# A change to a kernel

A Trainium2 kernel in raw Bass for eight cores. Each change is traced through the code before it is run; then its result is given, and at the end why.

## The inputs

From the reference program:

~~~python
D_MODEL = 1024
BATCH = 8
SEQ = 8192
DEPTH = 2
ATTN_WIDTH = D_MODEL // 2
HGRN_WIDTH = D_MODEL - ATTN_WIDTH
HEAD_DIM = 64
N_ATTN_HEADS = ATTN_WIDTH // HEAD_DIM
HGRN_EXPAND = 128
N_HGRN_HEADS = HGRN_WIDTH // HGRN_EXPAND
HGRN_HEAD_DIM = HGRN_WIDTH // N_HGRN_HEADS
DILATED_CONFIGS = ((128, 1), (512, 4), (2048, 16))
ATTN_BLOCK = 128
ROPE_THETA = 500000.0
ROPE_DIM = HEAD_DIM // 4
HGRN_CHUNK = 64
D_FF = 2816
FFN_RES_WEIGHT = 0.5
DEEPNORM_ALPHA = (2 * DEPTH) ** 0.25
DEEPNORM_BETA = (8 * DEPTH) ** -0.25
LN_EPS = 1e-5
RMS_EPS = 1e-6
N_SUBLAYERS = 3
IN_SPLITS = [int(s) for s in np.cumsum([ATTN_WIDTH] * 3 + [HGRN_WIDTH] * 3)]
IN_COLS = 3 * ATTN_WIDTH + 4 * HGRN_WIDTH
kernel_name = 'hybrid_dilated_attn_hgrn2_macaron'
def setup_inputs(seed: int = 0) -> dict:
    key = jax.random.key(seed)
    ks = jax.random.split(key, 16)
    nrm = jax.random.normal
    x = nrm(ks[0], (BATCH, SEQ, D_MODEL), jnp.float32)
    c = nrm(ks[1], (BATCH, D_MODEL), jnp.float32)
    positions = jnp.broadcast_to(jnp.arange(SEQ, dtype=jnp.int32)[None, :], (BATCH, SEQ))
    ln_g = 1.0 + 0.02 * nrm(ks[2], (DEPTH, N_SUBLAYERS, D_MODEL), jnp.float32)
    ln_b = 0.02 * nrm(ks[3], (DEPTH, N_SUBLAYERS, D_MODEL), jnp.float32)
    ada_w = nrm(ks[4], (DEPTH, D_MODEL, N_SUBLAYERS * 3 * D_MODEL), jnp.float32) * (0.1 * D_MODEL ** -0.5)
    ada_b = 0.02 * nrm(ks[5], (DEPTH, N_SUBLAYERS * 3 * D_MODEL), jnp.float32)
    ffn1_w_in = nrm(ks[6], (DEPTH, D_MODEL, 2 * D_FF), jnp.float32) * D_MODEL ** -0.5
    ffn1_w_out = nrm(ks[7], (DEPTH, D_FF, D_MODEL), jnp.float32) * (D_FF ** -0.5 * DEEPNORM_BETA)
    ffn2_w_in = nrm(ks[8], (DEPTH, D_MODEL, 2 * D_FF), jnp.float32) * D_MODEL ** -0.5
    ffn2_w_out = nrm(ks[9], (DEPTH, D_FF, D_MODEL), jnp.float32) * (D_FF ** -0.5 * DEEPNORM_BETA)
    mix_w_in = nrm(ks[10], (DEPTH, D_MODEL, IN_COLS), jnp.float32) * D_MODEL ** -0.5
    mix_w_out = nrm(ks[11], (DEPTH, D_MODEL, D_MODEL), jnp.float32) * (D_MODEL ** -0.5 * DEEPNORM_BETA)
    hgrn_norm_w = 1.0 + 0.02 * nrm(ks[12], (DEPTH, HGRN_WIDTH), jnp.float32)
    hgrn_lb_logits = 0.5 * nrm(ks[13], (DEPTH, HGRN_WIDTH), jnp.float32)
    return {'x': x, 'c': c, 'positions': positions, 'ln_g': ln_g, 'ln_b': ln_b,
            'ada_w': ada_w, 'ada_b': ada_b,
            'ffn1_w_in': ffn1_w_in, 'ffn1_w_out': ffn1_w_out,
            'ffn2_w_in': ffn2_w_in, 'ffn2_w_out': ffn2_w_out,
            'mix_w_in': mix_w_in, 'mix_w_out': mix_w_out,
            'hgrn_norm_w': hgrn_norm_w, 'hgrn_lb_logits': hgrn_lb_logits}
~~~

## The kernel

This version passes the check below. Parts that the changes do not touch are left out, as marked.

~~~python
import math
from contextlib import ExitStack
import numpy as np
import concourse.bass as bass
import concourse.mybir as mybir
from concourse.bass_utils import run_bass_kernel_spmd
F32 = mybir.dt.float32
BF16 = mybir.dt.bfloat16
I32 = mybir.dt.int32
AF = mybir.ActivationFunctionType
ALU = mybir.AluOpType
D = 1024
NCH = 8
DEPTH = 2
DFF = 2816
NHC = DFF // 128
# ... lines 17 to 22 left out
V_LNG = 144
V_LNB = 192
V_C = 240
V_NW = 248
V_LB = 256
NVEC = 264
# ... lines 29 to 33 left out
class Tracker:
    def __init__(self, nc, es):
        self.nc = nc
        self.es = es
        self.sems = {}
        self.cnt = {}
        self.seen = {}
        self.engs = {"pe": nc.tensor, "act": nc.scalar, "dve": nc.vector, "pool": nc.gpsimd, "sp": nc.sync}
        for n in self.engs:
            self.sems[n] = es.enter_context(nc.semaphore("s_" + n))
            self.cnt[n] = 0
# ... lines 45 to 50 stand in the diff
            self.alias[name] = key
            if key not in self.dsems:
                self.dsems[key] = [self.es.enter_context(self.nc.semaphore("d_" + key)), 0]
# ... lines 54 to 57 left out
    def wait(self, en, tok):
        if tok is None:
            return
        if isinstance(tok, list):
            for t in tok:
                self.wait(en, t)
            return
        key, sem, val = tok
        if self.seen[en].get(key, 0) >= val:
            return
# ... lines 68 to 73 stand in the diff
        inst.then_inc(self.sems[en], 1)
        return ("e_" + en, self.sems[en], self.cnt[en])
    def last(self, en):
        if self.cnt[en] == 0:
            return None
        return ("e_" + en, self.sems[en], self.cnt[en])
    def dma(self, en, deps, dname, out, in_):
        self.wait(en, deps)
        d = self.dsem(dname, en == "pool")
        self.engs[en].dma_start(out=out, in_=in_).then_inc(d[0], 16)
# ... lines 84 to 89 left out
    def barrier(self):
        toks = self.all_tokens()
        for en in self.engs:
            self.wait(en, toks)
        self.alias = {}
class Buf:
    def __init__(self, t):
        self.t = t
        self.w = {}
        self.r = {}
def _deps(reads, writes, deps, en=None):
# ... lines 101 to 117 left out
def opb(tr, en, reads, writes, fn, deps=None):
    tok = tr.op(en, _deps(reads, writes, deps, en), fn)
    _mark(tok, reads, writes)
    return tok
def dmab(tr, en, dname, reads, writes, out, in_, deps=None):
    tok = tr.dma(en, _deps(reads, writes, deps), dname, out, in_)
    _mark(tok, reads, writes)
    return tok
# ... lines 126 to 133 left out
def weave(gb, nb, ga, na):
    done = 0
    for i in range(nb):
        next(gb)
        while ga is not None and done * nb < (i + 1) * na:
            next(ga)
            done += 1
    for g in (ga, gb):
        if g is not None:
            for _ in g:
                pass
class Builder:
    def __init__(self, S, layers=DEPTH, debug_outs=(), stop_after=None):
        self.S = S
        self.layers = layers
        self.debug_outs = debug_outs
        self.stop_after = stop_after
    def sb(self, es, name, shape, dt):
        self.uid = getattr(self, "uid", 0) + 1
        return es.enter_context(self.nc.sbuf_tensor("sb%d_%s" % (self.uid, name), shape, dt))
    def ps(self, es, name, shape, dt=F32):
        self.uid = getattr(self, "uid", 0) + 1
        return es.enter_context(self.nc.psum_tensor("ps%d_%s" % (self.uid, name), shape, dt))
    def build(self):
        S = self.S
# ... lines 159 to 170 left out
        self.w_mix_in = dt_("mix_w_in", [DEPTH, D, IN_COLS], F32, kind="ExternalInput").ap()
        self.w_mix_out = dt_("mix_w_out", [DEPTH, D, D], F32, kind="ExternalInput").ap()
        self.out = dt_("out", [S, D], F32, kind="ExternalOutput").ap()
        def scratch(name, shape, dt):
            kind = "ExternalOutput" if name in self.debug_outs else "Internal"
            return dt_(name, shape, dt, kind=kind).ap()
        self.xT = [scratch("xT0", [D, S], F32), scratch("xT1", [D, S], F32)]
# ... lines 178 to 183 stand in the diff
            self.tr = Tracker(nc, es)
            self.setup(es)
            self.run_phases()
            self.tr.barrier()
        return nc
    def setup(self, es):
        nc, tr = self.nc, self.tr
# ... lines 191 to 197 left out
        self.vecs = self.sb(es, "vecs", [128, NVEC], F32)
        self.ada = self.sb(es, "ada", [128, DEPTH * 72], F32)
        self.msc = self.sb(es, "msc", [128, DEPTH * 72], F32)
# ... lines 201 to 206 stand in the diff
        t0 = tr.dma("sp", None, "setup_c", cst[:], self.consts_in)
        tok = tr.op("dve", t0, lambda e: e.tensor_copy(out=self.ident_f[:], in_=cst[:, 0:128]))
        tokb = tr.op("dve", tok, lambda e: e.tensor_copy(out=self.ident_b[:], in_=cst[:, 0:128]))
# ... lines 210 to 218 left out
        with ExitStack() as es2:
            vraw = self.sb(es2, "vraw", [128, 3, 128], F32)
            pst = self.ps(es2, "pst", [128, 512], F32)
# ... lines 222 to 233 left out
            tv = tr.op("dve", tp, lambda e: e.tensor_copy(out=self.vecs[:], in_=pst[:, 0:NVEC]))
# ... lines 235 to 252 left out
            ta = tr.op("dve", [tm, tv], lambda e: e.tensor_tensor(
                out=self.ada[:, 0:n], in0=psa[:, 0:n], in1=self.vecs[:, V_ADAB:V_ADAB + n], op=ALU.add))
            tlast = ta
            for l in range(self.layers):
                for sub in range(3):
                    base = l * 72 + sub * 24
                    rw = 1.0 if sub == 1 else 0.5
                    t1 = tr.op("dve", ta, lambda e: e.tensor_copy(out=self.msc[:, base:base + 8], in_=self.ada[:, base:base + 8]))
                    t2 = tr.op("dve", ta, lambda e: e.tensor_scalar(
                        out=self.msc[:, base + 8:base + 16], in0=self.ada[:, base + 8:base + 16],
                        scalar1=1.0, scalar2=None, op0=ALU.add))
# ... lines 264 to 275 stand in the diff
        d = self.nc.dram_tensor("dbg_" + name, list(shape), dt, kind="ExternalOutput").ap()
        self.tr.dma("sp", self.tr.all_tokens(), "dbg", d, ap)
    def epsc(self, eps):
# ... lines 279 to 298 left out
    def transpose_in(self):
        nc, tr, S = self.nc, self.tr, self.S
        with ExitStack() as es:
# ... lines 302 to 308 left out
            for it in range(S // 512):
# ... lines 310 to 313 left out
                for c in range(NCH):
# ... lines 315 to 320 left out
                    eng = "act" if c % 2 == 0 else "dve"
# ... lines 322 to 333 left out
        nc, tr, S = self.nc, self.tr, self.S
# ... lines 335 to 369 left out
    def rope_setup(self):
        nc, tr, S = self.nc, self.tr, self.S
        CW = min(2048, S)
        PI = math.pi
        with ExitStack() as es:
# ... lines 375 to 378 left out
            cK = Buf(None)
# ... lines 380 to 382 left out
            for i in range(S // CW):
# ... lines 384 to 388 left out
                C1 = 6.28125
                C2 = 2 * PI - C1
# ... lines 391 to 410 left out
            t4 = tr.op("dve", t3, lambda e: e.tensor_scalar(
                out=self.oml[:], in0=self.lbv[:], scalar1=-1.0, scalar2=1.0, op0=ALU.mult, op1=ALU.add))
            t5 = tr.op("dve", t3, lambda e: e.tensor_scalar(
                out=self.omn[:], in0=self.lbv[:], scalar1=-1.0, scalar2=None, op0=ALU.add))
            self.lb_tok = [t3, t4, t5]
            tr.barrier()
    def attn(self, l):
# ... lines 418 to 423 stand in the diff
            cK = Buf(None)
            cK.w = {t[0]: t for t in self.const_tok}
            wq = [B("a_wq%d" % k, [128, 1792], BF16) for k in range(NCH)]
            ht = [B("a_ht%d" % i, [128, NCH, 512], BF16) for i in range(4)]
            hv = B("a_hv", [128, NCH, 512], BF16)
# ... lines 429 to 440 left out
            acc = [B("a_ac%d" % h, [128, 2048], F32) for h in range(2)]
            rD = [B("a_rD%d" % i, [128, 512], F32) for i in range(2)]
            ao = B("a_ao", [128, 2048], BF16)
            pp = [P("a_pp%d" % i, [128, 512]) for i in range(2)]
            pss = [P("a_ps%d" % i, [128, 2, 512]) for i in range(2)]
            pn = [P("a_pn%d" % i, [128, 512]) for i in range(2)]
# ... lines 447 to 453 left out
            def load_h(s_, jl):
                t0 = s_ * 2048 + jl * 512
                dmab(tr, "sp", "a_lh%d" % jl, [], [ht[jl]], ht[jl].t[:],
                     self.hT[:, t0:t0 + 512].rearrange("(k p) t -> p k t", p=128))
# ... lines 458 to 466 left out
            def pre(n):
                s_, jl = divmod(n, 4)
# ... lines 469 to 593 left out
            def phaseB(i_):
# ... lines 595 to 659 left out
                def pv(o, blks, pt, has, first):
                    for h in range(2):
                        nd = pn[h]
                        for x, b in enumerate(blks):
# ... lines 664 to 670 left out
                            for cp in cps:
                                vb, vap = vsrc(o, b, cp)
# ... lines 673 to 680 left out
                def norm(T):
                    cols = slice(T * 512, (T + 1) * 512)
                    rd = rD[nxt("rD", 2)]
                    for h in range(2):
                        num = slice(h * 64, (h + 1) * 64)
                        den = slice((1 - h) * 64, (2 - h) * 64)
                        opb(tr, "act", [acc[h]], [rd], lambda e: e.activation(
                            out=rd.t[num, :].rearrange("p (r m) -> p r m", r=16), in_=quarter(acc[h], T)[den], func=AF.Ln))
# ... lines 689 to 695 stand in the diff
                if i_ == 0:
                    ld16(0, 0)
                    ld16(0, 1)
                ctx = scores(*units[0])
                for ui, (o, blks) in enumerate(units):
# ... lines 701 to 716 left out
                    nctx = scores(*units[ui + 1]) if ui + 1 < NU else None
                    yield
# ... lines 719 to 727 stand in the diff
                            av = quarter(acc[h], T)
                            opb(tr, "dve", [pn[h]], [acc[h]], lambda e: e.tensor_tensor(
                                out=av, in0=pn[h].t[:].rearrange("p (r m) -> p r m", r=16), in1=av, op=ALU.add))
                        norm(T)
                    ctx = nctx
                    yield
# ... lines 734 to 748 left out
            for n in range(4):
                for _ in pre(n):
                    pass
            for _ in phaseA(0):
                pass
            for i_ in range(NIT):
# ... lines 755 to 768 stand in the diff
        nwc = lambda h: self.vecs[:, V_NW + l * 4 + h:V_NW + l * 4 + h + 1]
        with ExitStack() as es:
            B = lambda name, shape, dt: Buf(self.sb(es, name, shape, dt))
            P = lambda name, shape, dt=F32: Buf(self.ps(es, name, shape, dt))
            cK = Buf(None)
            cK.w = {t[0]: t for t in self.const_tok + self.lb_tok + self.setup_tok}
            wh = [B("h_w%d" % i, [128, NCH, 512], BF16) for i in range(4)]
            wo = [B("h_wo%d" % i, [128, 2, D], BF16) for i in range(4)]
            ht = [B("h_ht%d" % i, [128, NCH, T], BF16) for i in range(2)]
            qs = [B("h_q%d" % h, [128, T], F32) for h in range(4)]
# ... lines 779 to 784 left out
            SG = [[B("h_SG%d%d" % (h, i), [128, T], BF16) for i in range(2)] for h in range(4)]
            VV = [[B("h_VV%d%d" % (c, i), [128, 512], BF16) for i in range(2)] for c in range(4)]
            sm = B("h_sm", [128, 4, 8], F32)
            ex = [B("h_ex%d" % i, [128, 4, 8], F32) for i in range(2)]
            W = B("h_W", [128, 512], F32)
# ... lines 790 to 796 stand in the diff
            ma = [B("h_ma%d" % i, [128, 4, T], BF16) for i in range(2)]
            xt = [[B("h_x%d%d" % (i, c), [128, T], F32) for c in range(NCH)] for i in range(2)]
            zb = [B("h_zb%d" % i, [128, T], BF16) for i in range(2)]
            zq = [B("h_zq%d" % i, [128, T], BF16) for i in range(2)]
            mean = B("h_mean", [128, T], F32)
            rstd = B("h_rstd", [128, T], F32)
            msq = rstd
# ... lines 804 to 807 left out
            psA = P("h_pA", [128, 512])
            psO = P("h_pO", [128, 512])
            psS = P("h_pS", [128, 512])
            psy = P("h_py", [128, 512])
            pst = [P("h_pt%d" % i, [128, 512]) for i in range(2)]
            cnt = {}
            def nxt(k, n):
# ... lines 815 to 821 stand in the diff
                    t = tr.dtok("h_w%d%d" % (g, hf))
                    wh[g].w[t[0]] = t
            for i in (2, 3, 0, 1):
                dmab(tr, "pool", "h_wo%d" % i, [], [wo[i]], wo[i].t[:],
# ... lines 826 to 835 left out
            def load_h(j):
                if j < NT:
                    b = j % 2
                    dmab(tr, "sp", "h_lh%d" % b, [], [ht[b]], ht[b].t[:],
                         self.hT[:, j * T:(j + 1) * T].rearrange("(k p) t -> p k t", p=128))
# ... lines 841 to 853 left out
            def proj(j, g, h):
                pq = pp[nxt("pp", 2)]
# ... lines 856 to 861 left out
            def a_f(j, h):
                pf = proj(j, 1, h)
                opb(tr, "act", [pf], [kg[h]], lambda e: e.activation(out=kg[h].t[:], in_=pf.t[:], func=AF.Sigmoid))
            def a_qg(j, i):
                h, w = divmod(i, 2)
                dst = SG[h][j % 2] if w else qs[h]
                pq = proj(j, 3 if w else 0, h)
                opb(tr, "act", [pq], [dst], lambda e: e.activation(out=dst.t[:], in_=pq.t[:], func=AF.Silu))
            def a_v(j, blk):
                pv = pp[nxt("pp", 2)]
                hb = ht[j % 2]
                for kc in range(NCH):
                    opb(tr, "pe", [wh[2], hb], [pv], lambda e: e.matmul(
# ... lines 875 to 881 stand in the diff
                        out=bb[h].t[:], in_=kg[h].t[:], func=AF.Ln, bias=lbc(h), scale=omc(h)))
                    opb(tr, "pool", [cK], [kg[h]], lambda e: e.tensor_scalar(
                        out=kg[h].t[:], in0=kg[h].t[:], scalar1=omn(h), scalar2=omc(h), op0=ALU.mult, op1=ALU.add))
            def a_scan(h):
                opb(tr, "dve", [rmask], [bb[h]], lambda e: e.tensor_tensor_scan(
                    out=bb[h].t[:], data0=rmask.t[:], data1=bb[h].t[:], initial=0.0, op0=ALU.mult, op1=ALU.add))
                b3 = bb[h].t[:].rearrange("p (n t) -> p n t", t=64)
                opb(tr, "dve", [bb[h]], [sm], lambda e: e.tensor_copy(out=sm.t[:, h, :].unsqueeze(2), in_=b3[:, :, 63:64]))
                b4 = bb[h].t[:].rearrange("p (n z t) -> p n z t", z=2, t=64)
                opb(tr, "dve", [sm], [bb[h]], lambda e: e.tensor_tensor(
                    out=b4[:, :, 0, :], in0=b4[:, :, 0, :],
                    in1=sm.t[:, h, :].rearrange("p (n z) -> p n z", z=2)[:, :, 0:1].to_broadcast([128, 4, 64]), op=ALU.subtract))
# ... lines 894 to 896 left out
            def a_exp(h):
                e = e1[h % 2]
                opb(tr, "act", [bb[h]], [e], lambda g: g.activation(out=e.t[:], in_=bb[h].t[:], func=AF.Exp))
                opb(tr, "act", [], [bb[h]], lambda g: g.activation(out=bb[h].t[:], in_=bb[h].t[:], func=AF.Exp, scale=-1.0))
                opb(tr, "pool", [qs[h], e], [QT[h]], lambda g: g.tensor_tensor(
                    out=QT[h].t[:], in0=qs[h].t[:], in1=e.t[:], op=ALU.mult))
# ... lines 903 to 909 stand in the diff
                        o = (h % 2) * 512 + c * 128
                        opb(tr, "pe", [KT[h], cK], [pq], lambda e: e.transpose(
                            pT[:, o:o + 128], KT[h].t[:, c * 128:(c + 1) * 128], self.ident_b[:]))
                opb(tr, "dve", [pq], [KK[h2]], lambda e: e.tensor_copy(
                    out=KK[h2].t[:], in_=pT[:, 0:1024].rearrange("p (k n) -> p k n", k=8)))
            def b_A(ch):
                c0 = ch * 128
# ... lines 917 to 939 left out
            def b_PS(j, ch):
                vb = VV[ch][j % 2]
# ... lines 942 to 950 left out
            def b_O(j, ch, am, sb):
                c0 = ch * 128
                vb = VV[ch][j % 2]
                for h in range(4):
                    hs = slice(h * 128, (h + 1) * 128)
                    opb(tr, "pe", [vb, am], [psO], lambda e: e.matmul(
# ... lines 957 to 981 stand in the diff
                for i, m in enumerate((0, 1, 2, 3, 4, 5, 6, 7)):
                    s_ = mat if m < 4 else mgt
                    opb(tr, "pe", [wo[m // 2], s_], [psy], lambda e: e.matmul(
                        psy.t[:], lhsT=wo[m // 2].t[:, m % 2, dc * 128:(dc + 1) * 128], rhs=s_.t[:, m % 4, :],
                        start=(i == 0), stop=(i == 7)))
                opb(tr, "dve", [psy, cK], [x], lambda e: e.scalar_tensor_tensor(
# ... lines 988 to 1050 stand in the diff
                            b_PS(p, ch)
                            sb_n = b_U(p, ch + 1) if ch < 3 else None
# ... lines 1053 to 1093 stand in the diff
        T = 512
        NT = S // T
        which = 0 if sub == 0 else 1
        base = l * 72 + sub * 24
        sh = lambda c: self.msc[:, base + c:base + c + 1]
        sc = lambda c: self.msc[:, base + 8 + c:base + 9 + c]
        gf = lambda c: self.msc[:, base + 16 + c:base + 17 + c]
        nb_ = l * 72 + (sub + 1) * 24
        sh2 = lambda c: self.msc[:, nb_ + c:nb_ + c + 1]
# ... lines 1103 to 1108 stand in the diff
            cK = Buf(None)
            cK.w = {t[0]: t for t in self.const_tok + self.setup_tok}
            w_in = self.sb(es, "w_in", [128, NCH, 2 * DFF], BF16)
            w_out = self.sb(es, "w_out", [128, NHC, D], BF16)
            wA = [Buf(w_in) for _ in range(NHC // 2)]
            wB = [Buf(w_out) for _ in range(NHC // 2)]
# ... lines 1115 to 1129 stand in the diff
            py = [P("f_py%d" % i, [128, 512]) for i in range(2)]
            pst = [P("f_ps%d" % i, [128, 512]) for i in range(2)]
            cnt = {}
            def nxt(k, n):
# ... lines 1134 to 1146 stand in the diff
            def mm1(t):
                for m in range(NHC):
                    i = nxt("pg", 2)
                    for half, pb in ((0, pg[i]), (1, pu[i])):
                        col0 = half * DFF + m * 128
                        for c in range(NCH):
                            opb(tr, "pe", [ht[c], wA[m // 2]], [pb], lambda e: e.matmul(
                                pb.t[:], lhsT=w_in[:, c, col0:col0 + 128], rhs=ht[c].t[:],
                                start=(c == 0), stop=(c == NCH - 1)))
                    s = sg[nxt("sg", 2)]
                    opb(tr, "act", [pg[i]], [s], lambda e: e.activation(out=s.t[:], in_=pg[i].t[:], func=AF.Silu))
                    opb(tr, "dve", [s, pu[i]], [hid[m]], lambda e: e.tensor_tensor(
                        out=hid[m].t[:], in0=s.t[:], in1=pu[i].t[:], op=ALU.mult))
                    yield
            def mm2(t):
# ... lines 1162 to 1173 stand in the diff
                            pb.t[:], lhsT=w_out[:, m, dc * 128:(dc + 1) * 128], rhs=hid[m].t[:],
                            start=(m == 0), stop=(m == NHC - 1)))
                    zc = z[dc]
                    opb(tr, "dve", [pb, cK], [zc], lambda e: e.scalar_tensor_tensor(
                        out=zc.t[:], in0=pb.t[:], scalar=gf(dc), in1=zc.t[:], op0=ALU.mult, op1=ALU.add))
                    q = qs if dc == 0 else zqt
# ... lines 1180 to 1184 left out
            def tail(t):
# ... lines 1186 to 1200 left out
                for dc in range(NCH):
                    eng = "dve" if dc % 2 == 0 else "pool"
# ... lines 1203 to 1207 left out
                    dmab(tr, "sp", "f_s%d" % dc, [zc], [], dst[dc * 128:(dc + 1) * 128, t * T:(t + 1) * T], zc.t[:])
                    if hdst is not None:
                        h = hb[dc % 2]
                        opb(tr, "act", [zc, cK], [h], lambda e: e.activation(
                            out=h.t[:], in_=zc.t[:], func=AF.Identity, bias=sh2(dc), scale=sc2(dc)))
                        dmab(tr, "sp", "f_sh%d" % (dc % 2), [h], [], hdst[dc * 128:(dc + 1) * 128, t * T:(t + 1) * T], h.t[:])
# ... lines 1214 to 1219 stand in the diff
            for m0 in range(0, NHC, 2):
                for half in range(2):
                    c0 = half * DFF + m0 * 128
                    b = wA[m0 // 2]
                    tok = tr.dma("pool", None, "w_a%d_%d" % (m0 // 2, half), w_in[:, :, c0:c0 + 256],
                                 self.w_ffn_in[which][l, :, c0:c0 + 256].rearrange("(c p) n -> p c n", p=128))
                    b.w[tok[0]] = tok
            for m0 in range(0, NHC, 2):
# ... lines 1228 to 1236 stand in the diff
                pass
            tr.barrier()
def host_consts():
# ... lines 1240 to 1281 left out
    S = 8192
# ... lines 1283 to 1286 left out
~~~

## The check

Each version is built for the chip and then run in the instruction-level simulator with its race detector on. The run must end, and the outputs must be finite and agree with the reference within bounds. A version can fail by a data race, a semaphore race, a deadlock, NaN or inf, wrong values, a read of memory that it has not written, or a refusal by the build. The simulator fills memory that was never written with NaN and refuses most reads of bytes that still belong to an earlier tile.

## Change 1, to the kernel above

~~~diff
--- before.py
+++ after.py
@@ -45,6 +45,7 @@
             self.seen[n] = {}
         self.dsems = {}
         self.alias = {}
+        self.pool_serial = False
     def dsem(self, name, soft=False):
         if name not in self.alias:
             key = "%s%d" % ("g" if soft else "q", len(self.alias))
@@ -68,6 +69,8 @@
         self.engs[en].wait_ge(sem, val)
         self.seen[en][key] = val
     def op(self, en, deps, inst_fn):
+        if en == "pool" and self.pool_serial:
+            self.wait(en, self.last(en))
         self.wait(en, deps)
         inst = inst_fn(self.engs[en])
         self.cnt[en] += 1
@@ -178,6 +181,7 @@
         self.mixT = scratch("mixT", [D, S], BF16)
         self.hT = scratch("hT", [D, S], BF16)
         self.vD = scratch("vD", [S, 1024], BF16)
+        self.lnr = scratch("lnr", [2, S], F32)
         self.cosT = scratch("cosT", [128, S], F32)
         self.sinT = scratch("sinT", [128, S], F32)
         with ExitStack() as es:
@@ -201,6 +205,7 @@
         self.lbv = self.sb(es, "lbv", [128, 8], F32)
         self.oml = self.sb(es, "oml", [128, 8], F32)
         self.omn = self.sb(es, "omn", [128, 8], F32)
+        self.cmb = self.sb(es, "cmb", [128, 32], F32)
         self.epst = self.sb(es, "epst", [128, 4], F32)
         es0 = ExitStack()
         cst = self.sb(es0, "cst", [128, NCST], F32)
@@ -264,12 +269,28 @@
                     tlast = tr.op("dve", ta, lambda e: e.tensor_scalar(
                         out=self.msc[:, base + 16:base + 24], in0=self.ada[:, base + 16:base + 24],
                         scalar1=1.0, scalar2=rw / ALPHA, op0=ALU.add, op1=ALU.mult))
+            tlast = self.combine(tlast, tv)
             self.setup_tok = [tlast, t1, t2, tv]
             self.dump("ada", self.ada[:], [128, DEPTH * 72])
             self.dump("msc", self.msc[:], [128, DEPTH * 72])
             self.dump("vecs", self.vecs[:], [128, NVEC])
             tr.barrier()
         es0.close()
+    def combine(self, tlast, tv):
+        tr = self.tr
+        tok = tlast
+        for l in range(self.layers):
+            g0 = V_LNG + (l * 3 + 1) * 8
+            b0 = V_LNB + (l * 3 + 1) * 8
+            m0 = l * 72 + 48
+            d0 = l * 16
+            ta = tr.op("dve", [tlast, tv], lambda e: e.tensor_tensor(
+                out=self.cmb[:, d0:d0 + 8], in0=self.vecs[:, g0:g0 + 8], in1=self.msc[:, m0 + 8:m0 + 16], op=ALU.mult))
+            tb = tr.op("dve", [tlast, tv], lambda e: e.tensor_tensor(
+                out=self.cmb[:, d0 + 8:d0 + 16], in0=self.vecs[:, b0:b0 + 8], in1=self.msc[:, m0 + 8:m0 + 16], op=ALU.mult))
+            tok = tr.op("dve", [ta, tb], lambda e: e.tensor_tensor(
+                out=self.cmb[:, d0 + 8:d0 + 16], in0=self.cmb[:, d0 + 8:d0 + 16], in1=self.msc[:, m0:m0 + 8], op=ALU.add))
+        return tok
     def dump(self, name, ap, shape, dt=F32):
         if not self.debug_outs:
             return
@@ -418,6 +439,7 @@
         nc, tr, S = self.nc, self.tr, self.S
         NSEG = S // 2048
         NIT = NSEG * 4
+        tr.pool_serial = True
         with ExitStack() as es:
             B = lambda name, shape, dt: Buf(self.sb(es, name, shape, dt))
             P = lambda name, shape, dt=F32: Buf(self.ps(es, name, shape, dt))
@@ -689,7 +711,7 @@
                     opb(tr, "act", [], [rd], lambda e: e.activation(out=rd.t[:], in_=rd.t[:], func=AF.Exp, scale=-1.0))
                     for h in range(2):
                         num = slice(h * 64, (h + 1) * 64)
-                        opb(tr, "dve", [acc[h], rd], [ao], lambda e: e.tensor_tensor(
+                        opb(tr, "pool", [acc[h], rd], [ao], lambda e: e.tensor_tensor(
                             out=ao.t[num, cols].rearrange("p (m r) -> p m r", r=16),
                             in0=acc[h].t[num, :].rearrange("p (r m) -> p m r", r=16)[:, T * 32:(T + 1) * 32, :],
                             in1=rd.t[num, :].rearrange("p (r m) -> p m r", r=16), op=ALU.mult))
@@ -719,9 +741,10 @@
                     pv(o, blks, *ctx, first=(ui >= 8 and (ui - 8) % 4 == 0))
                     if o == 2 and ui % 2 == 1:
                         k = ui // 2
-                        for h in range(2):
-                            opb(tr, "dve", [pn[h]], [acc[h]], lambda e: e.tensor_copy(
-                                out=acc[h].t[:, k * 512:(k + 1) * 512], in_=pn[h].t[:]))
+                        opb(tr, "dve", [pn[0]], [acc[0]], lambda e: e.tensor_copy(
+                            out=acc[0].t[:, k * 512:(k + 1) * 512], in_=pn[0].t[:]))
+                        opb(tr, "act", [pn[1]], [acc[1]], lambda e: e.copy(
+                            out=acc[1].t[:, k * 512:(k + 1) * 512], in_=pn[1].t[:]))
                     if ui >= 8 and (ui - 8) % 4 == 3:
                         T = (ui - 8) // 4
                         for h in range(2):
@@ -755,14 +778,13 @@
                 ga, na = (phaseA(i_ + 1), 16 + (12 if i_ + 5 < NIT else 0)) if i_ + 1 < NIT else (None, 0)
                 weave(phaseB(i_), 2 * NU, ga, na)
             tr.barrier()
+        tr.pool_serial = False
     def mixer_out(self, l, src, dst):
         nc, tr, S = self.nc, self.tr, self.S
         T = 512
         NT = S // T
         base = l * 72 + 24
         gf = lambda c: self.msc[:, base + 16 + c:base + 17 + c]
-        gcol = lambda c: self.vecs[:, V_LNG + (l * 3 + 1) * 8 + c:V_LNG + (l * 3 + 1) * 8 + c + 1]
-        bcol = lambda c: self.vecs[:, V_LNB + (l * 3 + 1) * 8 + c:V_LNB + (l * 3 + 1) * 8 + c + 1]
         lbc = lambda h: self.lbv[:, l * 4 + h:l * 4 + h + 1]
         omc = lambda h: self.oml[:, l * 4 + h:l * 4 + h + 1]
         omn = lambda h: self.omn[:, l * 4 + h:l * 4 + h + 1]
@@ -790,7 +812,8 @@
             U = B("h_U", [128, 512], F32)
             STb = [B("h_STb%d" % i, [128, 512], BF16) for i in range(2)]
             AM = [B("h_AM%d" % i, [128, 512], BF16) for i in range(2)]
-            ob = B("h_O", [128, 4, T], F32)
+            ob_t = self.sb(es, "h_O", [128, 4, T], F32)
+            ob = [Buf(ob_t) for _ in range(4)]
             osq = [B("h_osq%d" % i, [128, T], BF16) for i in range(2)]
             rt = [B("h_rt%d" % i, [128, T], F32) for i in range(2)]
             mg = [B("h_mg%d" % i, [128, 4, T], BF16) for i in range(2)]
@@ -815,7 +838,7 @@
                 v = cnt.get(k, 0)
                 cnt[k] = v + 1
                 return v % n
-            for g in (1, 0, 3, 2):
+            for g in (2, 1, 0, 3):
                 for hf in range(2):
                     dmab(tr, "pool", "h_w%d%d" % (g, hf), [], [Buf(None)], wh[g].t[:, 4 * hf:4 * hf + 4, :],
                          self.w_mix_in[l, hf * 512:(hf + 1) * 512, 1536 + g * 512:2048 + g * 512].rearrange("(c p) n -> p c n", p=128))
@@ -875,7 +898,7 @@
                         pv.t[:], lhsT=hb.t[:, kc, blk * 128:(blk + 1) * 128], rhs=wh[2].t[:, kc, :],
                         start=(kc == 0), stop=(kc == NCH - 1)))
                 vb = VV[blk][j % 2]
-                opb(tr, "act", [pv], [vb], lambda e: e.copy(out=vb.t[:], in_=pv.t[:]))
+                opb(tr, "dve", [pv], [vb], lambda e: e.tensor_copy(out=vb.t[:], in_=pv.t[:]))
             def a_ln():
                 for h in range(4):
                     opb(tr, "act", [kg[h], cK], [bb[h]], lambda e: e.activation(
@@ -903,7 +926,7 @@
                 opb(tr, "pool", [kg[h], bb[h]], [KT[h]], lambda g: g.tensor_tensor(
                     out=KT[h].t[:], in0=kg[h].t[:], in1=bb[h].t[:], op=ALU.mult))
             def b_tr(h2):
-                pq = psO if h2 == 0 else psS
+                pq = psS
                 pT = pq.t.bitcast(BF16)
                 for h in (2 * h2, 2 * h2 + 1):
                     for c in range(4):
@@ -957,25 +980,25 @@
                         psO.t[:, hs], lhsT=vb.t[:, hs], rhs=am.t[:, hs], start=True, stop=False))
                     opb(tr, "pe", [sb, QT[h]], [psO], lambda e: e.matmul(
                         psO.t[:, hs], lhsT=sb.t[:, hs], rhs=QT[h].t[:, c0:c0 + 128], start=False, stop=True))
-                opb(tr, "dve", [psO], [ob], lambda e: e.tensor_copy(
-                    out=ob.t[:, :, c0:c0 + 128], in_=psO.t[:].rearrange("p (h t) -> p h t", h=4)))
+                opb(tr, "dve", [psO], ob, lambda e: e.tensor_copy(
+                    out=ob_t[:, :, c0:c0 + 128], in_=psO.t[:].rearrange("p (h t) -> p h t", h=4)))
             def b_sq(h):
-                opb(tr, "act", [ob], [osq[h % 2]], lambda e: e.activation(
-                    out=osq[h % 2].t[:], in_=ob.t[:, h, :], func=AF.Square))
+                opb(tr, "act", [ob[h]], [osq[h % 2]], lambda e: e.activation(
+                    out=osq[h % 2].t[:], in_=ob_t[:, h, :], func=AF.Square))
             def b_rms(j, h):
-                pq = psA if h % 2 == 0 else psS
+                pq = psA if h % 2 == 0 else psO
                 r = rt[h % 2]
                 opb(tr, "pe", [osq[h % 2], cK], [pq], lambda e: e.matmul(
                     pq.t[:], lhsT=self.ones_h[:], rhs=osq[h % 2].t[:], start=True, stop=True))
                 opb(tr, "act", [pq, cK], [r], lambda e: e.activation(
                     out=r.t[:], in_=pq.t[:], func=AF.Ln, bias=self.epsc(RMS_EPS), scale=1.0))
                 opb(tr, "act", [], [r], lambda e: e.activation(out=r.t[:], in_=r.t[:], func=AF.Exp, scale=-0.5))
-                opb(tr, "pool", [r], [ob], lambda e: e.tensor_tensor(
-                    out=ob.t[:, h, :], in0=ob.t[:, h, :], in1=r.t[:], op=ALU.mult))
+                opb(tr, "pool", [r], [ob[h]], lambda e: e.tensor_tensor(
+                    out=ob_t[:, h, :], in0=ob_t[:, h, :], in1=r.t[:], op=ALU.mult))
             def b_go(j, h):
                 g = mg[j % 2]
-                opb(tr, "dve", [ob, SG[h][j % 2], cK], [g], lambda e: e.scalar_tensor_tensor(
-                    out=g.t[:, h, :], in0=ob.t[:, h, :], scalar=nwc(h), in1=SG[h][j % 2].t[:], op0=ALU.mult, op1=ALU.mult))
+                opb(tr, "dve", [ob[h], SG[h][j % 2], cK], [g], lambda e: e.scalar_tensor_tensor(
+                    out=g.t[:, h, :], in0=ob_t[:, h, :], scalar=nwc(h), in1=SG[h][j % 2].t[:], op0=ALU.mult, op1=ALU.mult))
             def c_mm(j, dc):
                 x = xt[j % 2][dc]
                 mgt, mat = mg[j % 2], ma[j % 2]
@@ -988,63 +1011,59 @@
                     out=x.t[:], in0=psy.t[:], scalar=gf(dc), in1=x.t[:], op0=ALU.mult, op1=ALU.add))
                 z, q = zb[dc % 2], zq[dc % 2]
                 opb(tr, "act", [x], [z], lambda e: e.copy(out=z.t[:], in_=x.t[:]))
-                opb(tr, "act", [x], [q], lambda e: e.activation(out=q.t[:], in_=x.t[:], func=AF.Square))
-            def c_st(dc):
+                opb(tr, "pool", [x], [q], lambda e: e.tensor_tensor(out=q.t[:], in0=x.t[:], in1=x.t[:], op=ALU.mult))
+            def c_st(j, dc):
+                x = xt[j % 2][dc]
+                dmab(tr, "sp", "h_sx%d%d" % (j % 2, dc), [x], [], dst[dc * 128:(dc + 1) * 128, j * T:(j + 1) * T], x.t[:])
                 z, q = zb[dc % 2], zq[dc % 2]
                 for s_, b in ((z, pst[0]), (q, pst[1])):
                     opb(tr, "pe", [s_, cK], [b], lambda e: e.matmul(
                         b.t[:], lhsT=self.ones_b[:], rhs=s_.t[:], start=(dc == 0), stop=(dc == NCH - 1)))
-            def c_fin():
+            def c_fin(j):
                 opb(tr, "act", [pst[0]], [mean], lambda e: e.activation(out=mean.t[:], in_=pst[0].t[:], func=AF.Copy, scale=1.0 / D))
-                opb(tr, "act", [pst[0]], [msq], lambda e: e.activation(out=msq.t[:], in_=pst[0].t[:], func=AF.Square, scale=1.0 / D))
-                opb(tr, "dve", [pst[1]], [msq], lambda e: e.scalar_tensor_tensor(
-                    out=msq.t[:], in0=pst[1].t[:], scalar=1.0 / D, in1=msq.t[:], op0=ALU.mult, op1=ALU.subtract))
+                opb(tr, "act", [pst[0]], [rstd], lambda e: e.activation(out=rstd.t[:], in_=pst[0].t[:], func=AF.Square, scale=1.0 / D))
+                opb(tr, "dve", [pst[1]], [rstd], lambda e: e.scalar_tensor_tensor(
+                    out=rstd.t[:], in0=pst[1].t[:], scalar=1.0 / D, in1=rstd.t[:], op0=ALU.mult, op1=ALU.subtract))
                 opb(tr, "act", [cK], [rstd], lambda e: e.activation(
                     out=rstd.t[:], in_=rstd.t[:], func=AF.Ln, bias=self.epsc(LN_EPS), scale=1.0))
                 opb(tr, "act", [], [rstd], lambda e: e.activation(out=rstd.t[:], in_=rstd.t[:], func=AF.Exp, scale=-0.5))
-            def t_dc(j, dc):
-                x = xt[j % 2][dc]
-                eng = "dve" if dc % 2 == 0 else "pool"
-                opb(tr, eng, [mean], [x], lambda e: e.tensor_tensor(out=x.t[:], in0=x.t[:], in1=mean.t[:], op=ALU.subtract))
-                opb(tr, eng, [rstd], [x], lambda e: e.tensor_tensor(out=x.t[:], in0=x.t[:], in1=rstd.t[:], op=ALU.mult))
-                opb(tr, "act", [cK], [x], lambda e: e.activation(
-                    out=x.t[:], in_=x.t[:], func=AF.Identity, bias=bcol(dc), scale=gcol(dc)))
-            def t_store(j):
-                b = j % 2
-                for c in range(NCH):
-                    dmab(tr, "sp", "h_sx%d%d" % (b, c), [xt[b][c]], [], dst[c * 128:(c + 1) * 128, j * T:(j + 1) * T], xt[b][c].t[:])
+                dmab(tr, "sp", "h_sm", [mean], [], self.lnr[0:1, j * T:(j + 1) * T], mean.t[0:1, :])
+                dmab(tr, "sp", "h_sr", [rstd], [], self.lnr[1:2, j * T:(j + 1) * T], rstd.t[0:1, :])
             load_h(0)
             load_h(1)
             load_x(0)
             load_a(0)
             load_x(1)
             load_a(1)
-            CS = {6: 0, 8: 1, 10: 2, 12: 3, 13: 4, 14: 5, 15: 6, 16: 7}
-            BS = {4: 0, 7: 1, 10: 2, 13: 3}
+            C1 = {8: 0, 10: 1, 12: 2, 14: 3, 16: 4, 18: 5}
+            C2 = {0: 6, 2: 7}
+            BS = {7: 0, 10: 1, 13: 2, 16: 3}
+            ok = lambda j: 0 <= j < NT
             for p in range(-1, NT + 2):
-                hasA = p + 1 < NT
-                hasB = 0 <= p < NT
-                hasC = 0 <= p - 1 < NT
-                hasT = 0 <= p - 2 < NT
                 am = None
                 for s in range(20):
-                    if hasT:
-                        if s < 8:
-                            t_dc(p - 2, s)
-                        if s == 8:
-                            t_store(p - 2)
-                        if s == 9:
+                    if ok(p - 2):
+                        if s in C2:
+                            c_mm(p - 2, C2[s])
+                        if s - 1 in C2:
+                            c_st(p - 2, C2[s - 1])
+                        if s == 3:
+                            c_fin(p - 2)
                             load_x(p)
                             load_a(p)
-                    if 0 <= p - 1 < NT and s == 0:
-                        b_go(p - 1, 2)
-                        b_go(p - 1, 3)
-                    if hasB:
-                        if s in (1, 2):
-                            b_tr(s - 1)
-                        if s == 2:
+                    if ok(p - 1):
+                        if s < 4:
+                            b_rms(p - 1, s)
+                        if s in (0, 1):
+                            b_sq(s + 2)
+                        if 1 <= s < 5:
+                            b_go(p - 1, s - 1)
+                    if ok(p):
+                        if s in (4, 5):
+                            b_tr(s - 4)
+                        if s == 5:
                             sb = b_U(p, 0)
-                        if s == 3:
+                        if s == 6:
                             am = b_A(0)
                         if s in BS:
                             ch = BS[s]
@@ -1053,41 +1072,32 @@
                             am_n = b_A(ch + 1) if ch < 3 else None
                             b_O(p, ch, am, sb)
                             am, sb = am_n, sb_n
-                        if s == 15:
+                        if s == 19:
                             b_sq(0)
                             b_sq(1)
-                        if s >= 16:
-                            b_rms(p, s - 16)
+                    if ok(p + 1):
+                        if s < 4:
+                            a_v(p + 1, s)
+                        elif s < 8:
+                            a_f(p + 1, s - 4)
+                        elif s < 16:
+                            a_qg(p + 1, s - 8)
+                        if s == 16:
+                            a_ln()
+                            load_h(p + 3)
                         if s in (16, 17):
-                            b_sq(s - 14)
-                        if s >= 18:
-                            b_go(p, s - 18)
-                    if hasA:
-                        if s < 4:
-                            a_f(p + 1, s)
-                        elif s < 12:
-                            a_qg(p + 1, s - 4)
-                        if s == 12:
-                            a_ln()
-                        if s in (13, 14):
-                            a_scan(2 * s - 26)
-                            a_scan(2 * s - 25)
-                        if 14 <= s < 18:
-                            a_v(p + 1, s - 14)
-                        if s == 15:
+                            a_scan(2 * s - 32)
+                            a_scan(2 * s - 31)
+                        if s == 17:
                             a_ex(p + 1)
-                        if s in (16, 17):
-                            a_exp(2 * s - 32)
-                            a_exp(2 * s - 31)
-                        if s == 18:
-                            load_h(p + 3)
-                    if hasC:
-                        if s in CS:
-                            c_mm(p - 1, CS[s])
-                        if s - 1 in CS:
-                            c_st(CS[s - 1])
-                        if s == 18:
-                            c_fin()
+                        if s in (18, 19):
+                            a_exp(2 * s - 36)
+                            a_exp(2 * s - 35)
+                    if ok(p - 1):
+                        if s in C1:
+                            c_mm(p - 1, C1[s])
+                        if s - 1 in C1:
+                            c_st(p - 1, C1[s - 1])
             tr.barrier()
     def ffn(self, l, sub, src, dst, hdst=None):
         nc, tr, S = self.nc, self.tr, self.S
@@ -1103,6 +1113,8 @@
         sc2 = lambda c: self.msc[:, nb_ + 8 + c:nb_ + 9 + c]
         gcol = lambda c: self.vecs[:, V_LNG + (l * 3 + sub) * 8 + c:V_LNG + (l * 3 + sub) * 8 + c + 1]
         bcol = lambda c: self.vecs[:, V_LNB + (l * 3 + sub) * 8 + c:V_LNB + (l * 3 + sub) * 8 + c + 1]
+        pg_ = lambda c: self.vecs[:, V_LNG + (l * 3 + 1) * 8 + c:V_LNG + (l * 3 + 1) * 8 + c + 1]
+        pb_ = lambda c: self.vecs[:, V_LNB + (l * 3 + 1) * 8 + c:V_LNB + (l * 3 + 1) * 8 + c + 1]
         with ExitStack() as es:
             B = lambda name, shape, dt: Buf(self.sb(es, name, shape, dt))
             P = lambda name, shape, dt=F32: Buf(self.ps(es, name, shape, dt))
@@ -1115,15 +1127,18 @@
             ht = [B("f_h%d" % c, [128, T], BF16) for c in range(NCH)]
             hid = [B("f_hid%d" % m, [128, T], BF16) for m in range(NHC)]
             z = [B("f_z%d" % c, [128, T], F32) for c in range(NCH)]
-            xc = [B("f_xc%d" % i, [128, T], F32) for i in range(3)]
+            NXC = 2 if sub == 2 else 3
+            xc = [B("f_xc%d" % i, [128, T], F32) for i in range(NXC)]
             sg = [B("f_sg%d" % i, [128, T], F32) for i in range(2)]
             zs = B("f_zs", [128, T], F32)
             qs = B("f_qs", [128, T], F32)
             zqt = B("f_zqt", [128, T], F32)
             zsb = B("f_zsb", [128, T], BF16)
             qsb = B("f_qsb", [128, T], BF16)
-            mean = B("f_mean", [128, T], F32)
-            rstd = B("f_rstd", [128, T], F32)
+            mean, rstd = zs, qs
+            pren = sub == 2
+            mi = [B("f_mi%d" % i, [128, T], F32) for i in range(2)] if pren else None
+            ri = [B("f_ri%d" % i, [128, T], F32) for i in range(2)] if pren else None
             hb = [B("f_hb%d" % i, [128, T], BF16) for i in range(2)] if hdst is not None else None
             pg = [P("f_pg%d" % i, [128, 512]) for i in range(2)]
             pu = [P("f_pu%d" % i, [128, 512]) for i in range(2)]
@@ -1134,13 +1149,31 @@
                 v = cnt.get(k, 0)
                 cnt[k] = v + 1
                 return v % n
+            def rload(t):
+                if pren:
+                    for i, b in enumerate((mi[t % 2], ri[t % 2])):
+                        dmab(tr, "sp", "f_lr%d%d" % (t % 2, i), [], [b], b.t[:],
+                             self.lnr[i:i + 1, t * T:(t + 1) * T].partition_broadcast(128))
+            def norm(t, b):
+                opb(tr, "pool", [mi[t % 2]], [b], lambda e: e.tensor_tensor(
+                    out=b.t[:], in0=b.t[:], in1=mi[t % 2].t[:], op=ALU.subtract))
+                opb(tr, "dve", [ri[t % 2]], [b], lambda e: e.tensor_tensor(
+                    out=b.t[:], in0=b.t[:], in1=ri[t % 2].t[:], op=ALU.mult))
             def xload(t, c):
-                b = xc[c % 3]
-                dmab(tr, "sp", "f_lc%d" % (c % 3), [], [b], b.t[:], src[c * 128:(c + 1) * 128, t * T:(t + 1) * T])
+                b = xc[c % NXC]
+                dmab(tr, "sp", "f_lc%d" % (c % NXC), [], [b], b.t[:], src[c * 128:(c + 1) * 128, t * T:(t + 1) * T])
             def hmake(t, c):
-                b = xc[c % 3]
+                b = xc[c % NXC]
+                s_, o_ = sc(c), sh(c)
+                if pren:
+                    norm(t, b)
+                    s_, o_ = self.cmb[:, l * 16 + c:l * 16 + c + 1], self.cmb[:, l * 16 + 8 + c:l * 16 + 9 + c]
                 opb(tr, "act", [b, cK], [ht[c]], lambda e: e.activation(
-                    out=ht[c].t[:], in_=b.t[:], func=AF.Identity, bias=sh(c), scale=sc(c)))
+                    out=ht[c].t[:], in_=b.t[:], func=AF.Identity, bias=o_, scale=s_))
+            def znorm(t, c):
+                norm(t, z[c])
+                opb(tr, "act", [cK], [z[c]], lambda e: e.activation(
+                    out=z[c].t[:], in_=z[c].t[:], func=AF.Identity, bias=pb_(c), scale=pg_(c)))
             def zload(t):
                 for c in range(NCH):
                     dmab(tr, "sp", "f_lz%d" % c, [], [z[c]], z[c].t[:], src[c * 128:(c + 1) * 128, t * T:(t + 1) * T])
@@ -1162,12 +1195,13 @@
                 for dc in range(NCH):
                     if t + 1 < NT and dc < 4:
                         if dc == 0:
-                            for c in range(3):
+                            rload(t + 1)
+                            for c in range(NXC):
                                 xload(t + 1, c)
                         for c in (2 * dc, 2 * dc + 1):
                             hmake(t + 1, c)
-                            if c + 3 < NCH:
-                                xload(t + 1, c + 3)
+                            if c + NXC < NCH:
+                                xload(t + 1, c + NXC)
                     pb = py[dc % 2]
                     for m in range(NHC):
                         opb(tr, "pe", [hid[m], wB[m // 2]], [pb], lambda e: e.matmul(
@@ -1214,6 +1248,13 @@
                     yield
                 if t + 1 < NT:
                     zload(t + 1)
+                    if pren:
+                        yield
+                        yield
+                        for c in range(NCH):
+                            znorm(t + 1, c)
+                            yield
+            rload(0)
             for c in range(NCH):
                 xload(0, c)
                 hmake(0, c)
@@ -1228,9 +1269,12 @@
                 dmab(tr, "pool", "w_b%d" % (m0 // 2), [], [wB[m0 // 2]], w_out[:, m0:m0 + 2, :],
                      self.w_ffn_out[which][l, m0 * 128:(m0 + 2) * 128, :].rearrange("(m p) d -> p m d", p=128))
             zload(0)
+            if pren:
+                for c in range(NCH):
+                    znorm(0, c)
             pending = None
             for t in range(NT):
-                weave(mm1(t), NHC, pending, 12 if pending is not None else 0)
+                weave(mm1(t), NHC, pending, 0 if pending is None else 22 if pren and t < NT else 12)
                 mm2(t)
                 pending = tail(t)
             for _ in pending:
~~~

### Trace

1. The hunks, in order.
- Tracker: `pool_serial` makes each Pool op wait on the previous Pool op; true only inside `attn`.
- New DRAM `lnr` [2, S] f32; new SBUF `cmb` [128, 32] f32, written by `combine`.
- `attn`: the `ao` multiply moves to Pool; the `pn[1]` evacuation moves to ACT.
- `mixer_out`: `ob` becomes four Bufs over `ob_t`; weight order (2,1,0,3); `a_v` copy on DVE; `b_tr` always in `psS`; `b_rms` in `psA`/`psO`; `q` square on Pool; `c_st` stores x before normalisation; `c_fin` stores row 0 of `mean`, `rstd` to `lnr`; `t_dc`, `t_store` removed; slot schedule rewritten.
- `ffn`: `xc` has 2 slots for sub 2; `mean, rstd = zs, qs`; new `mi`, `ri`, `rload`, `norm`, `znorm`; weave count 22.

2. `combine`. `m0 = l*72+48` is the sub 2 block: shift at `m0`, scale at `m0+8`. Then (n·g+b)·sc+sh = n·(g·sc) + (b·sc+sh), which matches `cmb[d0:d0+8]` and `cmb[d0+8:d0+16]`. Is `msc` written first? `tlast` is the highest DVE count of the loop, and the Trainium skill, "PSUM — Partial Sum Buffer", states that the VectorE queue is strict FIFO; the wait on that count covers `t1`, `t2`. The third op waits `[ta, tb]`. With `d0+16` at most 32, the writes stay inside `cmb`, and `tr.barrier()` follows.

3. `attn`, Pool multiply. Operands `acc`, `rd`, `ao` are all made by `B`, so SBUF. For h=1, out, in0 and in1 all use `num` = 64:128, the same start partition. Reads `[acc[h], rd]` and write `[ao]` are declared as before. The two h ops write disjoint partitions and `pool_serial` orders them anyway. Later writers of `acc[h]` pick up the Pool token through the Buf's read marks.

4. `attn`, ACT copy. DVE reads `pn[0]`, ACT reads `pn[1]`; each is [128, 512] f32, one 2 KiB bank each, so there is no shared bank. The later DVE add declares `[acc[h]]` as written and so depends on the ACT token. `_deps` is left out.

5. Mixer schedule for tile j, producer before consumer in issue order.
- p=j-1: `a_v` s0-3, `a_f` s4-7, `a_qg` s8-15, `a_ln` s16, scans s16-17, `a_ex` s17, `a_exp` s18-19. At s16 `a_ln()` stands above `a_scan(0)`, `a_scan(1)`.
- p=j: `b_tr` s4,5; `b_U(0)` s5 after `b_tr(1)`; `b_A(0)` s6; `b_O` s7,10,13,16; `b_sq(0,1)` s19.
- p=j+1: `b_rms` s0-3; `b_sq(2,3)` s0,1; `b_go` s1-4; `c_mm` 0-5 at s8-18.
- p=j+2: `c_mm` 6,7 at s0,2; `c_st` s1,3; `c_fin` s3.
The range ends at p=NT+1, where p-2=NT-1 is the last tile, so it finishes.

6. Overwrites by tile p+1 during p. `QT`, `KT` are rewritten at s18-19; the last reads are `b_O` s16 and `b_A(3)` s13. `VV[.][(p+1)%2]` is written s0-3, last read at p-1 s16. `SG[h][(p+1)%2]` is written s8-15 and was read by `b_go(p-1)` at s1-4, earlier. `ht[(p+1)%2]`: `load_h(p+3)` at s16 follows `a_qg` s15. `kg` is written s4-7, read s18-19 of the previous trip. `osq[0]`: `b_rms(0)` reads before `b_sq(2)` writes in the same slot, since `b_rms` is printed first; `osq[1]` likewise at s1. `ob_t`: `b_go(p-1,3)` at s4 precedes `b_O(p,0)` at s7, which declares all four Bufs as written. `mg[j%2]` is read until p=j+2 s2 and rewritten at p=j+3 s1. `ma`, `xt` reload at s3 after `c_mm(7)` s2 and `c_st(7)` s3; the store is a declared read of `x`, so the load waits for it. Every reuse falls after its last reader.

7. PSUM in the mixer. `b_tr(1)` rewrites `psS` after the DVE copy of `b_tr(0)`, a declared read. `psO` takes `b_rms` at s1, s3 with `start=True, stop=True`, away from `b_O` at s7-16. `pst` accumulates from `c_st(0)` (s9) to `c_st(7)` (next s3), `c_fin` reads at s3, and the next `start` comes at s9. `zb[dc%2]`, `zq[dc%2]`: `c_mm(5)` s18, `c_st(5)` s19, `c_mm(6)` s0, `c_st(6)` s1; each is consumed before the same parity returns. `b_A`, `b_U`, `b_PS` are left out.

8. Pool square: `x` f32 SBUF in, `q` bf16 SBUF out; the passing `a_exp` lines are not needed for this, as both memories are reachable by GpSimd and only PSUM is barred. `pool_serial` is false here, but its input comes from a DVE op whose token it waits on.

9. `lnr`. The ones matmul gives every partition the same sum, so row 0 holds the statistic. The stores read `mean`, `rstd` as declared, so the next `c_fin` waits for them. Each semaphore `h_sm`, `h_sr` has one DMA in flight for the same reason. All NT column blocks are written, and `tr.barrier()` ends the phase before `rload`. The broadcast repeats a source element, which the Trainium skill, "DMA: Bandwidth & Descriptors", allows; the destination's leading dim is 128.

10. `ffn` with NXC=2. dc=0: loads c0→xc0, c1→xc1; `hmake(0)`, load c2→xc0; `hmake(1)`, load c3→xc1. dc=3: `hmake(6)`, `hmake(7)`, no load as 8 and 9 exceed NCH. The chain is DMA, Pool subtract, DVE multiply, ACT read, each declared on `b`. `mi[(t+1)%2]` is loaded in `mm2(t)`; its last readers are `znorm(t-1)`, issued during `mm1(t-1)`, earlier. `znorm(t+1)` runs in `tail(t)`, and `weave` drains the generator before `mm2(t+1)` reads `z`.

11. Weave count. `mm1` yields 22 times and `ga` is advanced 22 times. Does `tail` yield that often? New yields: 2 + 8 = 10. The old count 12 held for `tail(t)` with t ≤ NT-2, so it has at least 12, giving at least 22. `pending` inside the loop is `tail(t-1)` with t ≤ NT-1, so `t + 1 < NT` holds there and no `next` runs dry.

12. `mean, rstd = zs, qs`. Each pair is one Buf, so ordering is tracked. `tail(t)` is drained before `mm2(t+1)` rewrites `zs`, `qs`. Whether `tail` reads `zs` or `qs` after writing `mean` lies in lines 1186-1200, left out; the names `zsb`, `qsb` and `pst` point to statistics taken from bf16 copies through PSUM.

13. SBUF in `ffn`, per partition, sub 2: `w_in` 90112, `w_out` 45056, `ht` 8192, `hid` 22528, `z` 16384, `xc` 4096, `sg` 4096, `zs/qs/zqt` 6144, `zsb/qsb` 2048, `mi/ri` 8192: 206848. Before: `xc` 6144 and `mean/rstd` 4096 instead of `mi/ri`: 204800, and 206848 with `hb` for a call with `hdst`. The name `sh2` at `(sub+1)*24` points to `hdst` being used with sub 0; `run_phases` is left out. If so, the peak grows only by `cmb`, 128 bytes. Printed persistent tensors: 1056 + 1152 + 96 + 128 + 16 = 2448, total 209296 against about 212992; identity and ones tensors are left out, so the sum cannot be closed.

14. Weighing. No printed line shows a fault. The open risks are space in the sub 2 `ffn`, equal to the old peak plus 128 bytes, and the `zs/qs` alias in unseen lines. The riskiest new access is the `rload` read of `lnr`, closed by `tr.barrier()` at the end of `mixer_out`. The forecast is a pass.

Verdict before the run: it passes the check (chance of passing: 70 in 100).

### Result

The version passed the check. It also gave the right result on a Trainium2 chip.

## Why change 1 passed

A near version failed with a data race:

~~~text
RaceCondition: Serialization hazard (Pool instruction with Q7 core 0 reading SBUF partitions 64-79 then Pool instruction with Q7 core 4 reading SBUF partitions 64-79): the earlier instruction is Pool instruction #332 and engine Pool is only synchronized with Pool instructions through #331 when the current instruction issues; two Q7 cores both reading, or both writing, the same 16 SBUF partitions at the same time can corrupt data and hang the Pool engine (seen on trn2 hardware). Make the Pool engine wait for the earlier instruction's completion before it issues the current one.
Earlier instruction:
[cut]
~~~

From that version to this one:

~~~diff
--- before.py
+++ after.py
@@ -46,4 +46,5 @@
         self.dsems = {}
         self.alias = {}
+        self.pool_serial = False
     def dsem(self, name, soft=False):
         if name not in self.alias:
@@ -69,4 +70,6 @@
         self.seen[en][key] = val
     def op(self, en, deps, inst_fn):
+        if en == "pool" and self.pool_serial:
+            self.wait(en, self.last(en))
         self.wait(en, deps)
         inst = inst_fn(self.engs[en])
@@ -437,4 +440,5 @@
         NSEG = S // 2048
         NIT = NSEG * 4
+        tr.pool_serial = True
         with ExitStack() as es:
             B = lambda name, shape, dt: Buf(self.sb(es, name, shape, dt))
@@ -775,4 +779,5 @@
                 weave(phaseB(i_), 2 * NU, ga, na)
             tr.barrier()
+        tr.pool_serial = False
     def mixer_out(self, l, src, dst):
         nc, tr, S = self.nc, self.tr, self.S
~~~

The easiest place to break was the `ao` multiply in `attn`'s `norm`, moved from `"dve"` to `"pool"`. For h=1 `num` is 64:128, so it starts at partition 64. The near version lacks only the `pool_serial` lines, and its message reports Pool #332 (Q7 core 0) and a later Pool instruction (core 4) both reading partitions 64-79, with Pool synchronised only through #331. The pair is not named; one is likely this multiply, the other an adjacent Pool op in `attn`. On trn2 this has been seen to corrupt data and hang the engine, as the message says; this kernel, the near version, was not run on a chip. `self.wait(en, self.last(en))`, active under `tr.pool_serial = True`, makes each Pool op wait for its predecessor's completion, which is the repair the message asks for.

The rule, that two Q7 cores may not both read or both write the same 16 partitions at once, comes from the message. The Trainium skill, "GPSIMD Engine Reference", says consecutive Pool instructions are no barrier between cores. In the earlier kernel this multiply ran on DVE. With the flag false again in `mixer_out` and `ffn`, the new Pool square and `norm` subtract span all 128 partitions; the run raised nothing there.

The trace in hindsight. The forecast was right, but by a partly wrong cause: step 14 named the `rload` read of `lnr` as riskiest, while the near version shows that the risk was unserialised Pool ops in `attn`, likely with the moved multiply among them. Step 3 touched the deciding line, "`pool_serial` orders them anyway", yet treated it as spare, weighed Pool against Pool only for the writes of the two h ops, and missed the read-read hazard with neighbouring Pool ops. Step 11 holds: the kernel that passed with a count of 12 shows that `tail` yields at least 12 times, and the ten new yields make 22. Steps 4, 7, 12 and 13 left points open because they rest on lines that are not printed. Step 10 is loose in "8 and 9 exceed NCH": 8 equals `NCH`, and the test `c + NXC < NCH` skips the load all the same. The space sums recount correctly (206848, 209296). The pass and the chip result settle the `zs/qs` alias, the weave count and the SBUF fit.

To carry over. When an elementwise op on a partition slice that does not start at 0 is moved to Pool, check which Pool instructions can stand next to it and whether a wait on the previous Pool op's completion separates them, reads against reads included.
